# A change to a kernel

A Trainium2 kernel in raw Bass for eight cores. Each change is traced through the code before it is run; then its result is given, and at the end why.

## The inputs

From the reference program:

~~~python
D_MODEL = 1024
BATCH = 8
SEQ = 4096
DEPTH = 4
PLE_DIM = 256
CHUNK = 128
A_WIDTH = D_MODEL
A_GROUPS = 8
A_GROUP_DIM = A_WIDTH // A_GROUPS
B_HEAD_DIM = 64
B_HEADS = D_MODEL // (2 * B_HEAD_DIM)
B_WIDTH = B_HEADS * 2 * B_HEAD_DIM
Q_BLOCK = 128
EPS = 1e-6
NEG = -1e30
IN_WIDTHS = (A_WIDTH, A_WIDTH, A_WIDTH, B_WIDTH, B_WIDTH, B_WIDTH, B_WIDTH, D_MODEL, D_MODEL)
IN_TOTAL = sum(IN_WIDTHS)
SPLIT_POINTS = tuple(int(c) for c in np.cumsum(IN_WIDTHS)[:-1])
kernel_name = "hybrid_gmlp_diffattn_gated_block"
def setup_inputs(seed: int = 0) -> dict:
    key = jax.random.key(seed)
    ks = jax.random.split(key, 20)
    def nrm(k, shape, scale):
        return jax.random.normal(k, shape, jnp.float32) * scale
    return {
        "x": nrm(ks[0], (BATCH, SEQ, D_MODEL), 1.0),
        "p": nrm(ks[1], (DEPTH, BATCH, SEQ, PLE_DIM), 1.0),
        "norm_g": 1.0 + nrm(ks[2], (DEPTH, D_MODEL), 0.05),
        "w_in": nrm(ks[3], (DEPTH, D_MODEL, IN_TOTAL), D_MODEL ** -0.5),
        "a_ln_g": 1.0 + nrm(ks[4], (DEPTH, A_WIDTH), 0.05),
        "a_ln_b": nrm(ks[5], (DEPTH, A_WIDTH), 0.02),
        "a_ws": nrm(ks[6], (DEPTH, A_GROUPS, CHUNK, CHUNK), CHUNK ** -0.5),
        "a_bs": 1.0 + nrm(ks[7], (DEPTH, A_GROUPS, CHUNK), 0.05),
        "lam_q": nrm(ks[8], (DEPTH, 2, B_HEAD_DIM), 0.1),
        "lam_k": nrm(ks[9], (DEPTH, 2, B_HEAD_DIM), 0.1),
        "subln_g": 1.0 + nrm(ks[10], (DEPTH, 2 * B_HEAD_DIM), 0.05),
        "w_a_out": nrm(ks[11], (DEPTH, A_WIDTH, D_MODEL), A_WIDTH ** -0.5),
        "w_b_out": nrm(ks[12], (DEPTH, B_WIDTH, D_MODEL), B_WIDTH ** -0.5),
        "w_o": nrm(ks[13], (DEPTH, D_MODEL, D_MODEL), D_MODEL ** -0.5),
        "ple_norm_g": 1.0 + nrm(ks[14], (DEPTH, D_MODEL), 0.05),
        "w_ple": nrm(ks[15], (DEPTH, PLE_DIM, D_MODEL), PLE_DIM ** -0.5),
        "w_ple_gate": nrm(ks[16], (DEPTH, D_MODEL, D_MODEL), D_MODEL ** -0.5),
        "final_g": 1.0 + nrm(ks[17], (D_MODEL,), 0.05),
    }
~~~

## The kernel

This version passes the check below. Parts that the changes do not touch are left out, as marked.

~~~python
import math
import numpy as np
import concourse.bass as bass
import concourse.mybir as mybir
from concourse.bass_utils import run_bass_kernel_spmd
F32 = mybir.dt.float32
BF16 = mybir.dt.bfloat16
AF = mybir.ActivationFunctionType
ALU = mybir.AluOpType
AX = mybir.AxisListType
P = 128
D = 1024
NCH = 8
INW = 9216
PLE = 256
EPS = 1e-6
# ... lines 17 to 20 left out
class _Op:
    __slots__ = ("eng", "fn", "reads", "writes", "dkey", "deps", "sig", "event", "barrier")
    def __init__(self, eng, fn, reads, writes, dkey):
        self.eng = eng
        self.fn = fn
        self.reads = reads
        self.writes = writes
# ... lines 28 to 40 left out
    def op(self, eng, fn, reads=(), writes=(), dkey=None):
# ... lines 42 to 174 left out
class Arena:
    def __init__(self, nc, track, nbytes):
        self.n16 = nbytes // 2
        self.t = nc.alloc_sbuf_tensor("arena", [P, self.n16], BF16)
        self.off = 0
        self.top = 0
        self.track = track
    def alloc(self, key, nelem, dtype):
        n16 = nelem * (2 if dtype == F32 else 1)
        n16 = (n16 + 15) // 16 * 16
        assert self.off + n16 <= self.n16, f"arena overflow {key} {self.off + n16} > {self.n16}"
        ap = self.t[:, self.off:self.off + n16]
        self.track.place(key, self.off, self.off + n16)
        self.off += n16
        self.top = max(self.top, self.off)
        if dtype == F32:
            return ap.bitcast(F32)[:, 0:nelem]
        return ap[:, 0:nelem]
    def ring(self, key, count, nelem, dtype):
# ... lines 194 to 200 stand in the diff
    NHB = 8
    JT = TB // P
    HH = TB // 512
    NSLOT = NL * NB
    NWS = 5
    KTS = 4
    def din(name, shape, dt=F32):
        return nc.dram_tensor(name, shape, dt, kind="ExternalInput").ap()
    def dscr(name, shape, dt):
        return nc.dram_tensor(name, shape, dt, kind="Internal").ap()
    x_in = din("x", [S, D])
    p_in = din("p", [NL, S, PLE])
    norm_g = din("norm_g", [NL, D])
    w_in = din("w_in", [NL, D, INW])
    a_ln_g = din("a_ln_g", [NL, D])
    a_ln_b = din("a_ln_b", [NL, D])
# ... lines 217 to 225 left out
    w_ple = din("w_ple", [NL, PLE, D])
    w_ple_gate = din("w_ple_gate", [NL, D, D])
    final_g = din("final_g", [1, D])
    consts = din("consts", [P, 4 * P])
    out = nc.dram_tensor("out", [S, D], F32, kind="ExternalOutput").ap()
    WNAMES = (["v0", "v1", "u0", "u1", "vb0", "vb1", "k0", "k1", "q0", "q1", "zb0", "zb1", "z0", "z1",
               "gb0", "gb1", "ga0", "ga1"], ["a0", "a1"], ["b0", "b1", "o0", "o1", "pg0", "pg1"])
    WIDX = {nm: i for i, nm in enumerate(WNAMES[0] + WNAMES[1] + WNAMES[2])}
    WCOL = {"u": C_U, "v": C_VA, "z": C_ZA, "q": C_Q, "k": C_K, "vb": C_VB, "zb": C_ZB, "ga": C_GA, "gb": C_GB}
    WMAT = {"a": w_a_out, "b": w_b_out, "o": w_o, "pg": w_ple_gate}
    wbc = dscr("wbc", [NL, len(WIDX), P, 8 * 512], BF16)
    wb_ple = dscr("wb_ple", [NL, P, 2 * D], BF16)
    rwd = dscr("rwd", [NL, 8, P], F32)
    biasd = dscr("biasd", [NL, P, D], F32)
    wstd = dscr("wstd", [NL, P, D], BF16)
    xs = dscr("xs", [S, D], F32)
    QT = dscr("QT", [2, 8, P, S], BF16)
    KT = dscr("KT", [2, 8, P, S], BF16)
    VH = dscr("VH", [2, 8, P, NT, 130], BF16)
    ZBs = dscr("ZBs", [2, 8, P, S], BF16)
# ... lines 246 to 252 stand in the diff
    def DMA(out_ap, in_ap, reads, writes, dkey, q="sp", **kw):
        e = eng[q]
        T.op(q, lambda: e.dma_start(out=out_ap, in_=in_ap, **kw), reads, writes, dkey)
    def MM(out_ap, lhsT, rhs, start, stop, reads, writes):
        T.op("pe", lambda: pe.matmul(out_ap, lhsT=lhsT, rhs=rhs, start=start, stop=stop,
                                     skip_group_check=True), reads, writes)
    def TR(out_ap, in_ap, reads, writes):
        T.op("pe", lambda: pe.transpose(out_ap, in_ap, ident), list(reads) + ["ident"], writes)
    def ACT(out_ap, in_ap, func, reads, writes, scale=None, accum=None):
        kw = {}
        if scale is not None:
            kw["scale"] = scale
        if accum is not None:
            kw["accum_out"] = accum
        T.op("act", lambda: act.activation(out=out_ap, in_=in_ap, func=func, **kw), reads, writes)
    def RECIP(out_ap, in_ap, reads, writes):
        T.op("dve", lambda: dve.reciprocal(out=out_ap, in_=in_ap), reads, writes)
    def RSUM(out_ap, in_ap, reads, writes):
        T.op("dve", lambda: dve.tensor_reduce(out=out_ap, in_=in_ap, op=ALU.add, axis=AX.X), reads, writes)
    def TS(e, out_ap, in0, s1, s2, op0, op1, reads, writes):
        eo = eng[e]
        if op1 is None:
            T.op(e, lambda: eo.tensor_scalar(out=out_ap, in0=in0, scalar1=s1, scalar2=None, op0=op0),
                 reads, writes)
        else:
            T.op(e, lambda: eo.tensor_scalar(out=out_ap, in0=in0, scalar1=s1, scalar2=s2, op0=op0, op1=op1),
                 reads, writes)
    def STT(out_ap, in0, scalar, in1, op0, op1, reads, writes, accum=None):
        kw = {} if accum is None else {"accum_out": accum}
        T.op("dve", lambda: dve.scalar_tensor_tensor(out=out_ap, in0=in0, scalar=scalar, in1=in1,
                                                     op0=op0, op1=op1, **kw), reads, writes)
    def TT(e, out_ap, in0, in1, op, reads, writes):
        eo = eng[e]
        T.op(e, lambda: eo.tensor_tensor(out=out_ap, in0=in0, in1=in1, op=op), reads, writes)
    def COPY(e, out_ap, in_ap, reads, writes):
        if e == "act":
            ACT(out_ap, in_ap, AF.Copy, reads, writes)
        else:
            eo = eng[e]
            T.op(e, lambda: eo.tensor_copy(out=out_ap, in_=in_ap), reads, writes)
# ... lines 293 to 301 stand in the diff
    mmin = ar.alloc("mmin", 2 * P, BF16)
    mmin2 = mmin.rearrange("p (m q) -> p m q", m=2)
    neghalf = ar.alloc("neghalf", 16, F32)
    fgB = ar.alloc("fgB", D, F32)
    gB = ar.alloc("gB", D, F32)
    plgB = ar.alloc("plgB", D, F32)
    biasT = ar.alloc("biasT", D, F32)
    WsT = ar.alloc("WsT", D, BF16)
    lngc = ar.alloc("lngc", 8 * NL, F32)
    sgcol = ar.alloc("sgcol", NL, F32)
    neglam = ar.alloc("neglam", NL, F32)
    wplS = ar.alloc("wplS", 2 * D, BF16)
    wplS3 = wplS.rearrange("p (c n) -> p c n", c=2)
    wslots = ar.ring("wsl", NWS, 8 * 512, BF16)
    kv_mark = ar.off
    ktB = ar.ring("kt", 2, S, BF16)
    vB = ar.ring("v", 2, NT * 130, BF16)
# ... lines 319 to 325 stand in the diff
    rsB = ar.ring("rsB", 6, 8, F32)
    r_mark = ar.off
    vhat = ar.alloc("vhat", JT * D, BF16)
    ar.off = r_mark
    thga = ar.alloc("thga", 8 * TB, BF16)
    ar.off = r_mark
    mgT = ar.alloc("mgT", 8 * TB, BF16)
    vhat3 = vhat.rearrange("p (j d) -> p j d", j=JT)
# ... lines 334 to 336 left out
    hT = ar.alloc("hT", 8 * TB, BF16)
    ar.off = r_mark
    ob = ar.alloc("ob", 8 * TB, BF16)
# ... lines 340 to 342 left out
    gu = ar.alloc("gu", 8 * TB, BF16)
    ar.off = r_mark
    x1r = ar.ring("x1", 4, D, F32)
    gu3 = gu.rearrange("p (c t) -> p c t", c=8)
    r_mark = ar.off
    gv = ar.ring("gv", 2, D, F32)
    ar.off = r_mark
    thb = ar.ring("thb", 2, TB, BF16)
    gya = ar.ring("gya", 2, TB, BF16)
    r_mark = ar.off
    hpT = ar.ring("hpT", 2, D, BF16)
    pTt = ar.ring("pTt", 2, 2 * P, BF16)
    thp = ar.ring("thp", 2, 512, BF16)
    tC = ar.ring("tC", 1, 512, F32)
    pt_f = ar.ring("pt_f", 2, PLE, F32)
    pt_b = ar.ring("pt_b", 2, PLE, BF16)
    r_end = ar.off
    ar.off = r_mark
    thz = ar.ring("thz", 2, 512, BF16)
    s2z = ar.ring("s2z", 2, 512, BF16)
# ... lines 363 to 370 stand in the diff
    stt_ = ar.ring("stt", 2, 20, F32)
    cnt = {}
    def nxt(name, mod):
# ... lines 374 to 381 stand in the diff
    ws_tok = ar.alloc("ws_tok", D, F32)
    rwB = ar.alloc("rwB", D, F32)
    bsB = ar.alloc("bsB", D, F32)
    ws_b = ar.alloc("ws_b", D, BF16)
    biasP = ar.alloc("biasP", D, F32)
    wstP = ar.alloc("wstP", D, BF16)
# ... lines 388 to 393 left out
    ar.off = late_off
    def wsrc(l, nm):
        stem, half = nm[:-1], int(nm[-1])
# ... lines 397 to 400 left out
    def cast_ops(l):
        for nm in WNAMES[0] + WNAMES[1] + WNAMES[2]:
            dst = wbc[l, WIDX[nm]].rearrange("p (c n) -> c p n", c=8)
            src = wsrc(l, nm).rearrange("(c p) n -> c p n", p=P)
            yield lambda dst=dst, src=src, nm=nm: DMA(
                dst, src, [], [("wb", l, nm)], ("cast", WIDX[nm]), q="pool", max_dma_last_dim=4096)
        dst = wb_ple[l].rearrange("p (c n) -> c p n", c=2)
# ... lines 408 to 418 left out
    def w_load():
        i = wst["load"]
        if i < len(worder):
            wst["load"] += 1
            l, nm = worder[i]
# ... lines 424 to 432 left out
    def layer_spatial(l):
        DMA(biasT, biasd[l], [("biasd", l)], ["biasT"], "k_biasT")
# ... lines 435 to 438 left out
    def prologue():
        DMA(cst_f, consts, [], ["cst_f"], "k_cst")
        COPY("dve", ident, cst_f[:, 0:P], ["cst_f"], ["ident"])
        for m in range(2):
            COPY("dve", mmin2[:, m, :], cst_f[:, P:2 * P], ["cst_f"], ["mmin"])
        MEMSET("dve", neghalf, -0.5, ["neghalf"])
        tril01 = cst_f[:, 2 * P:3 * P]
        DMA(fgB, final_g[0, :].partition_broadcast(P), [], ["fgB"], "k_fg")
        ws3 = ws_tok.rearrange("p (g s) -> p g s", g=8)
        for l in range(NL):
# ... lines 449 to 455 stand in the diff
            DMA(lnbc, a_ln_b[l].rearrange("(g c) -> c g", c=P), [], ["lnbc"], "k_lnb", allow_slow_non_contiguous=True)
            TS("dve", lnbc, lnbc, 0.5, None, ALU.mult, None, ["lnbc"], ["lnbc"])
            DMA(lq, lam_q[l, :].partition_broadcast(P), [], ["lq"], "k_lq")
            DMA(lk, lam_k[l, :].partition_broadcast(P), [], ["lk"], "k_lk")
            TT("dve", lq, lq, lk, ALU.mult, ["lq", "lk"], ["lq"])
# ... lines 461 to 463 left out
            TT("dve", ng, lexp[:, 1:2], lexp[:, 0:1], ALU.subtract, ["lexp"], ["neglam"])
            TS("dve", ng, ng, -li, None, ALU.add, None, ["neglam"], ["neglam"])
            DMA(ws3, a_ws[l].rearrange("g t s -> t g s"), [], ["ws_tok"], "k_ws")
            for g in range(8):
                TT("dve", ws3[:, g, :], ws3[:, g, :], tril01, ALU.mult, ["ws_tok", "cst_f"], ["ws_tok"])
# ... lines 469 to 471 left out
            COPY("dve", ws_b, ws_tok, ["ws_tok"], ["ws_b"])
            b = dbank()
            for g in range(8):
                TR(psb16(b)[:, g * P:(g + 1) * P], ws_b[:, g * P:(g + 1) * P], ["ws_b"], [("ps", b)])
            COPY("dve", wstP, psb16(b), [("ps", b)], ["wstP"])
# ... lines 477 to 479 left out
            TS("dve", bsB, bsB, 0.5, None, ALU.mult, None, ["bsB"], ["bsB"])
            for g in range(8):
                gs = slice(g * P, (g + 1) * P)
                STT(biasP[:, gs], rwB[:, gs], lnbc[:, g:g + 1], bsB[:, gs], ALU.mult, ALU.add,
                    ["rwB", "bsB", "lnbc"], ["biasP"])
            DMA(biasd[l], biasP, ["biasP"], [("biasd", l)], "k_biasd")
        layer_params(0)
        layer_spatial(0)
        layer_ple(0)
    def group8(b, lhs, rhs, reads):
        for k in range(8):
# ... lines 491 to 516 stand in the diff
        COPY("act", hT3[:, :, j * P:(j + 1) * P], psb16(b).rearrange("p (c t) -> p c t", c=8),
             [("ps", b)], [("hT", j)])
# ... lines 519 to 531 stand in the diff
            ti = j % 2
            st = stt_[ti]
            for hh in range(2):
                wr, w3 = wv[hh]
                b = dbank()
                run(group8(b, lambda k: hT3[:, k, j * P:(j + 1) * P], lambda k: w3[:, k, :], [("hT", j), wr]))
                ACT(gv[ti][:, hh * 512:(hh + 1) * 512], ps[:, b, :], AF.Gelu, [("ps", b)], [("gv", ti, hh)])
                T.op("dve", lambda o=st[:, hh * 6:(hh + 1) * 6], i_=gv[ti][:, hh * 512:(hh + 1) * 512]:
# ... lines 540 to 555 stand in the diff
            wr, w3 = w_take(l, f"u{i}")
            for c4 in range(4):
                ct = i * 4 + c4
                for hh in range(HH):
                    b = dbank()
                    run(group8(b, lambda k: w3[:, k, c4 * P:(c4 + 1) * P],
                               lambda k: hT3[:, k, hh * 512:(hh + 1) * 512], hres[hh] + [wr]))
                    ACT(gu3[:, ct, hh * 512:(hh + 1) * 512], ps[:, b, :], AF.Gelu, [("ps", b)], [("gu", ct, hh)])
            w_load()
        yield 0.0
        wvb = [w_take(l, "vb0"), w_take(l, "vb1")]
        for j in range(JT):
            vi = nxt("vst", 2)
            v3 = vst[vi].rearrange("p (h e) -> p h e", e=130)
            MEMSET("pool", v3[:, :, 128:130], 1.0, [("vst", vi)])
            for hh in range(2):
                wr, w3 = wvb[hh]
                b = dbank()
                yield from group8(b, lambda k: hT3[:, k, j * P:(j + 1) * P], lambda k: w3[:, k, :], [("hT", j), wr])
                COPY("dve", v3[:, 4 * hh:4 * hh + 4, 0:128], ps[:, b, :].rearrange("p (h e) -> p h e", h=4),
                     [("ps", b)], [("vst", vi)])
            g = blk * JT + j
            DMA(VH[par, :, :, g, :].rearrange("h p e -> p h e"), v3, [("vst", vi)], [("VH", par, g)],
# ... lines 579 to 581 left out
        def chan(nm):
            for i in range(2):
                wr, w3 = w_take(l, f"{nm}{i}")
                for c4 in range(4):
                    ct = i * 4 + c4
                    for hh in range(HH):
                        b = dbank()
                        yield from group8(b, lambda k: w3[:, k, c4 * P:(c4 + 1) * P],
                                          lambda k: hT3[:, k, hh * 512:(hh + 1) * 512], hres[hh] + [wr])
                        yield (ct, hh, b)
                w_load()
        for nm, dst in (("k", KT), ("q", QT)):
            si = 0
            for r in chan(nm):
                if not isinstance(r, tuple):
                    yield r
# ... lines 598 to 649 stand in the diff
                if not isinstance(r, tuple):
                    yield r
# ... lines 652 to 665 stand in the diff
        for r in chan("ga"):
            if not isinstance(r, tuple):
                yield r
                continue
            ct, hh, b = r
            ACT(thga3[:, ct, hh * 512:(hh + 1) * 512], ps[:, b, :], AF.Tanh, [("ps", b)], [("thga", ct, hh)], scale=0.5)
    def A_out(s):
        l, blk = divmod(s, NB)
        par = l % 2
        t0 = blk * TB
        for i in range(2):
# ... lines 677 to 683 stand in the diff
                    yield from group8(b, lambda k: w3[:, k, c4 * P:(c4 + 1) * P], lambda k: gu3[:, k, hs],
                                      [("gu", k, hh) for k in range(8)] + [wr])
                    STT(stg[si][:, hs], thga3[:, ct, hs], 1.0, ps[:, b, :], ALU.add, ALU.mult,
                        [("thga", ct, hh), ("ps", b)], [("stg", si)])
                DMA(GAYA[par, ct, :, t0:t0 + TB], stg[si], [("stg", si)], [("gyT", par, ct, blk)],
                    ("stg", si), q="pool")
            w_load()
    ob_ready = {}
    def load_ob(s):
        l, blk = divmod(s, NB)
        par = l % 2
        t0 = blk * TB
        for hh in range(HH):
            DMA(ob3[:, :, hh * 512:(hh + 1) * 512],
                OBT[par].rearrange("c p t -> p c t")[:, :, t0 + hh * 512:t0 + (hh + 1) * 512],
                [("obT", par, c, blk) for c in range(8)], [("ob", hh)], ("ob", hh))
        ob_ready[s] = True
    def C_main(s, s_next):
        l, blk = divmod(s, NB)
        par = l % 2
        t0 = blk * TB
# ... lines 705 to 712 left out
        for i in range(2):
            wr, w3 = w_take(l, f"b{i}")
            for c4 in range(4):
                ct = i * 4 + c4
                bi = ct % 2
                for hh in range(HH):
                    hs = slice(hh * 512, (hh + 1) * 512)
                    b = dbank()
                    yield from group8(b, lambda k: w3[:, k, c4 * P:(c4 + 1) * P], lambda k: ob3[:, k, hs],
                                      [("ob", hh), wr])
                    mg = mgT3[:, ct, hs]
                    STT(mg, thb[bi][:, hs], 1.0, ps[:, b, :], ALU.add, ALU.mult, [("thb", bi), ("ps", b)],
                        [("mgT", ct, hh)])
                    TT("dve", mg, mg, gya[bi][:, hs], ALU.add, [("mgT", ct, hh), ("gya", bi)], [("mgT", ct, hh)])
                if ct + 2 < 8:
                    load_gates(ct + 2)
            w_load()
        wo = [w_take(l, "o0"), w_take(l, "o1")]
        wg = [w_take(l, "pg0"), w_take(l, "pg1")]
# ... lines 732 to 738 stand in the diff
        def O(j):
            xi = j % 4
            sc = ssC[xi]
            ti = j % 2
            xr = xc.pop(j)
            for hh in range(2):
                wr, w3 = wo[hh]
                hs = slice(hh * 512, (hh + 1) * 512)
                b = dbank()
                yield from group8(b, lambda k: mgT3[:, k, j * P:(j + 1) * P], lambda k: w3[:, k, :],
                                  [("mgT", k, j // 4) for k in range(8)] + [wr])
                STT(x1r[xi][:, hs], ps[:, b, :], 0.5, xt[xr][:, hs], ALU.mult, ALU.add,
# ... lines 751 to 761 stand in the diff
            b = dbank()
            for c in range(8):
                TR(psb16(b)[:, c * P:(c + 1) * P], xn[ni][:, c * P:(c + 1) * P], [("xn", ni)], [("ps", b)])
            COPY("act", hpT[ti], psb16(b), [("ps", b)], [("hpT", ti)])
            yield 0.45
            b = dbank()
            for c in range(2):
                TR(psb16(b)[:, c * P:(c + 1) * P], pt_b[ti][:, c * P:(c + 1) * P], [("pt_b", ti)], [("ps", b)])
            COPY("act", pTt[ti], psb16(b)[:, 0:2 * P], [("ps", b)], [("pTt", ti)])
        def G(j):
            ti = j % 2
            xi = j % 4
            g = blk * JT + j
            sc = ssC[xi]
            hp3 = hpT[ti].rearrange("p (c t) -> p c t", c=8)
            pT3 = pTt[ti].rearrange("p (c t) -> p c t", c=2)
            for hh in range(2):
                wr, w3 = wg[hh]
                hs = slice(hh * 512, (hh + 1) * 512)
                b = dbank()
                yield from group8(b, lambda k: hp3[:, k, :], lambda k: w3[:, k, :], [("hpT", ti), wr])
                hi = nxt("thp", 2)
                ACT(thp[hi], ps[:, b, :], AF.Tanh, [("ps", b)], [("thp", hi)], scale=0.5)
# ... lines 785 to 808 stand in the diff
                    load_x(it + 1)
            if it == JT - 1:
                w_load()
# ... lines 812 to 823 stand in the diff
    COST_C = 48 * 1.728 + 16 * 0.43 + 8 * 0.45
    COST_A = 16 * 8 * 1.728 + 16 * 0.23
    def dense(s):
        if s >= 0:
            yield from A_out(s)
        if s >= 1:
            yield from C_main(s - 1, s + 1 if s + 1 < NSLOT else None)
        if (s + 1) % NB == 0 and s + 1 < NSLOT and s >= 0:
            pass
        if s + 1 < NSLOT:
            yield from A_main(s + 1, s >= 1)
# ... lines 835 to 843 left out
    steps = []
    for s in range(NSLOT):
        blk = s % NB
        for h in range(NHB):
            for qj in range(JT):
                qt = blk * JT + qj
                for k0 in range(0, qt + 1, KTS):
                    steps.append((s, h, qj, k0, min(KTS, qt + 1 - k0)))
    NS = len(steps)
    assert NS % 2 == 0
    def load_head(s, h):
        l, blk = divmod(s, NB)
        par = l % 2
        i = h % 2
        t0 = blk * TB
        n = (blk + 1) * TB
        nk = (blk + 1) * JT
# ... lines 861 to 873 left out
    def serve_heads():
        while wanted and wanted[0][0] in qkv_done:
            loaded.add(wanted[0])
            load_head(*wanted.pop(0))
    def emit_S(n):
        if n >= NS:
            return
        s, h, qj, k0, nk = steps[n]
# ... lines 882 to 884 left out
        for j in range(nk):
            for m in range(2):
                rows = slice(m * 64, (m + 1) * 64)
                MM(ps[:, sb + m, j * P:(j + 1) * P], ktB[i][rows, (k0 + j) * P:(k0 + j + 1) * P],
                   qB[i][rows, qj * P:(qj + 1) * P], True, True, [("kt", i), ("q", i)], [("ps", sb + m)])
    def emit_EXP(n):
        if n >= NS:
            return
# ... lines 893 to 902 stand in the diff
    def emit_PV(n):
        s, h, qj, k0, nk = steps[n]
        l = s // NB
        par = l % 2
        blk = s % NB
# ... lines 908 to 919 stand in the diff
        ei = nxt("rsB", 6)
        rs = rsB[ei]
# ... lines 922 to 929 stand in the diff
        STT(of, O3[:, 1, 0:P], rs[:, 2:3], of, ALU.mult, ALU.add, [("oS", ki), ("rs2", ei), ("o_f", fi)],
# ... lines 931 to 943 stand in the diff
            STT(onB[oi], psb16(b), sgcol[:, l:l + 1], zbB[i], ALU.mult, ALU.mult, [("ps", b), "sgcol", ("zb", i)],
                res)
            t0 = blk * TB
            DMA(OBT[par, h, :, t0:t0 + TB], onB[oi], res, [("obT", par, h, blk)], ("ost", oi), q="pool")
            need_head(s, h + 2)
            if h == NHB - 1:
                load_ob(s)
        deferred.append((n + 1, part2))
        if qj == JT - 1:
            deferred.append((n + 3, finish))
    def run_deferred(upto):
        deferred.sort(key=lambda d: d[0])
        while deferred and deferred[0][0] <= upto:
            deferred.pop(0)[1]()
    casts = []
    for l in range(1, NL):
        casts.append(list(cast_ops(l)))
# ... lines 961 to 965 left out
    run(dense(-1))
    need_head(0, 0)
    need_head(0, 1)
    emit_S(0)
# ... lines 970 to 975 stand in the diff
        if blk == 1 and l > 0:
            layer_ple(l)
        if blk == NB - 1 and l + 1 < NL:
            layer_params(l + 1)
            layer_spatial(l + 1)
        mine = [i for i in range(n, NS) if steps[i][0] == s]
        weight = [0.45 * steps[i][4] / KTS + 0.12 * steps[i][4] / 2 + 0.1 for i in mine]
# ... lines 983 to 985 left out
        st = {"done": 0.0, "w": 0.0, "end": False}
        def pull(target):
            while not st["end"] and st["done"] < target:
                try:
                    st["done"] += next(gen)
                except StopIteration:
                    st["end"] = True
        todo = casts[l] if l < len(casts) and blk < max(NB - 1, 1) else []
        nslots = max(NB - 1, 1)
        share = todo[blk * len(todo) // nslots:(blk + 1) * len(todo) // nslots] if todo else []
        ci = 0
        npairs = len(mine) // 2
        for p in range(npairs):
            a = n
            w2 = weight[2 * p] + weight[2 * p + 1]
            while ci < len(share) and ci * npairs <= p * len(share):
                share[ci]()
                ci += 1
# ... lines 1004 to 1015 stand in the diff
        while ci < len(share):
# ... lines 1017 to 1025 stand in the diff
    return nc, T
def make_consts():
    c = np.zeros((P, 4 * P), np.float32)
    c[:, 0:P] = np.eye(P, dtype=np.float32)
    k = np.arange(P)[:, None]
# ... lines 1031 to 1036 left out
def _get_program(S, NL):
    key = (S, NL)
    if key not in _PROG_CACHE:
        _PROG_CACHE[key] = build_program(S, NL)
    return _PROG_CACHE[key][0]
def make_in_maps(x, p, norm_g, w_in, a_ln_g, a_ln_b, a_ws, a_bs, lam_q, lam_k, subln_g,
                 w_a_out, w_b_out, w_o, ple_norm_g, w_ple, w_ple_gate, final_g, n_cores):
    f = lambda a: np.ascontiguousarray(np.asarray(a, dtype=np.float32))
    NL = w_in.shape[0]
# ... lines 1046 to 1061 left out
def kernel(x, p, norm_g, w_in, a_ln_g, a_ln_b, a_ws, a_bs, lam_q, lam_k, subln_g,
           w_a_out, w_b_out, w_o, ple_norm_g, w_ple, w_ple_gate, final_g):
    x = np.asarray(x)
    B, S, _ = x.shape
    NL = np.asarray(w_in).shape[0]
# ... lines 1067 to 1072 left out
~~~

## The check

Each version is built for the chip and then run in the instruction-level simulator with its race detector on. The run must end, and the outputs must be finite and agree with the reference within bounds. A version can fail by a data race, a semaphore race, a deadlock, NaN or inf, wrong values, a read of memory that it has not written, or a refusal by the build. The simulator fills memory that was never written with NaN and refuses most reads of bytes that still belong to an earlier tile.

## Change 1, to the kernel above

~~~diff
--- before.py
+++ after.py
@@ -194,7 +194,7 @@
         return [self.alloc((key, i), nelem, dtype) for i in range(count)]
 def build_program(S, NL, TB=1024, last_final=True):
     assert S % TB == 0 and TB == 1024
-    nc = bass.Bass("TRN2", target_bir_lowering=False)
+    nc = bass.Bass("TRN2", target_bir_lowering=False, dynamic_dma_scratch_size=8192)
     T = Tracker(nc)
     NT = S // P
     NB = S // TB
@@ -246,7 +246,7 @@
     THB = dscr("THB", [2, 8, P, S], BF16)
     GAYA = dscr("GAYA", [2, 8, P, S], BF16)
     OBT = dscr("OBT", [2, 8, P, S], BF16)
-    ar = Arena(nc, T, 212832)
+    ar = Arena(nc, T, 221024)
     ps = nc.alloc_psum_tensor("ps", [P, 8, 512], F32)
     eng = T.eng_obj
     pe, act, dve, pool, sp = eng["pe"], eng["act"], eng["dve"], eng["pool"], eng["sp"]
@@ -293,9 +293,9 @@
     def MEMSET(e, ap, val, writes):
         eo = eng[e]
         T.op(e, lambda: eo.memset(ap, val), (), writes)
-    def rsqrt_pool(out_ap, in_ap, mul, add, tmp_ap, reads, writes, tmpres):
-        TS("pool", tmp_ap, in_ap, mul, add, ALU.mult, ALU.add, reads, [tmpres])
-        TT("pool", out_ap, tmp_ap, neghalf[:, 0:tmp_ap.shape[1]], ALU.pow, [tmpres, "neghalf"], writes)
+    def rsqrt_pool(out_ap, in_ap, add, reads, writes):
+        TS("pool", out_ap, in_ap, add, None, ALU.add, None, reads, writes)
+        TT("pool", out_ap, out_ap, neghalf[:, 0:out_ap.shape[1]], ALU.pow, list(writes) + ["neghalf"], writes)
     def psb16(b):
         return ps[:, b, :].bitcast(BF16)
     ident = ar.alloc("ident", P, BF16)
@@ -319,7 +319,7 @@
     kv_end = ar.off
     qB = ar.ring("q", 2, TB, BF16)
     zbB = ar.ring("zb", 2, TB, BF16)
-    pT = ar.ring("pT", 3, 1024, BF16)
+    pT = ar.ring("pT", 4, 1024, BF16)
     oS = ar.ring("oS", 2, 260, F32)
     o_f = ar.ring("o_f", 3, P, F32)
     onB = ar.ring("onB", 2, 8 * P, BF16)
@@ -363,8 +363,8 @@
     t1 = ar.ring("t1", 1, 512, F32)
     vst = ar.ring("vst", 2, 8 * 130, BF16)
     ar.off = max(r_end, ar.off)
-    stg = ar.ring("stg", 2, TB, BF16)
-    xt = ar.ring("xt", 3, D, F32)
+    stg = ar.ring("stg", 3, TB, BF16)
+    xt = ar.ring("xt", 4, D, F32)
     xn = ar.ring("xn", 3, D, BF16)
     ssA = ar.ring("ssA", 4, 4, F32)
     ssC = ar.ring("ssC", 4, 8, F32)
@@ -374,8 +374,40 @@
         v = cnt.get(name, 0)
         cnt[name] = v + 1
         return v % mod
+    stamp = {4: -4, 5: -3, 6: -2, 7: -1}
+    obank = {"b": 4, "t": 0}
+    def tick(b):
+        stamp[b] = obank["t"]
+        obank["t"] += 1
+        return b
+    pending = []
+    held = set()
+    busy = set()
+    def pick():
+        taken = busy | {obank["b"]}
+        if not [b for b in stamp if b not in taken and b not in held]:
+            flush()
+        return min((b for b in stamp if b not in taken and b not in held), key=lambda b: stamp[b])
     def dbank():
-        return 5 + nxt("dbank", 3)
+        busy.clear()
+        b = tick(pick())
+        busy.add(b)
+        return b
+    def side_bank():
+        return tick(pick())
+    def next_obank():
+        new = pick()
+        tick(obank["b"])
+        obank["b"] = tick(new)
+    def lag(fn, *banks):
+        pending.append(fn)
+        held.update(banks)
+    def flush():
+        todo = list(pending)
+        pending.clear()
+        held.clear()
+        for fn in todo:
+            fn()
     late_off = ar.off
     ar.off = kv_mark
     cst_f = ar.alloc("cst_f", 4 * P, F32)
@@ -449,7 +481,7 @@
             li = lambda_init(l)
             sg = sgcol[:, l:l + 1]
             DMA(sg, subln_g[l, :].rearrange("(p o) -> p o", o=1), [], ["sgcol"], "k_sg")
-            TS("dve", sg, sg, (1.0 - li) * 0.5, None, ALU.mult, None, ["sgcol"], ["sgcol"])
+            TS("dve", sg, sg, (1.0 - li) * 0.5 * math.sqrt(P), None, ALU.mult, None, ["sgcol"], ["sgcol"])
             lg = lngc[:, l * 8:(l + 1) * 8]
             DMA(lg, a_ln_g[l].rearrange("(g c) -> c g", c=P), [], ["lngc"], "k_lng", allow_slow_non_contiguous=True)
             TS("dve", lg, lg, 0.5, None, ALU.mult, None, ["lngc"], ["lngc"])
@@ -491,26 +523,33 @@
             MM(ps[:, b, :], lhs(k), rhs(k), k == 0, k == 7, reads, [("ps", b)])
             if k == 3:
                 yield 0.864
+        flush()
         yield 0.864
     qkv_done = set()
     hres = [[("hT", j) for j in range(4 * hh, 4 * hh + 4)] for hh in range(2)]
     def xsrc(l):
         return x_in if l == 0 else xs
     xslots = {}
-    def T1a(s, j):
+    xload = {}
+    def T1x(s, j):
         l, b = divmod(s, NB)
         g = b * JT + j
-        xi = nxt("xt", 3)
+        xi = nxt("xt", 4)
+        xload[j] = xi
+        DMA(xt[xi], xsrc(l)[g * P:(g + 1) * P, :], [("xs", g)] if l else [], [("xt", xi)], ("xt", xi))
+    def T1a(j):
+        xi = xload.pop(j)
         ni = nxt("xn", 3)
         ai = nxt("ssA", 4)
-        xslots[j] = ni
+        xslots[j] = (xi, ni, ai)
+        ACT(xn[ni], xt[xi], AF.Square, [("xt", xi)], [("xn", ni), ("ssA", ai)], accum=ssA[ai][:, 0:1], scale=D ** -0.5)
+        rsqrt_pool(ssA[ai][:, 1:2], ssA[ai][:, 0:1], EPS, [("ssA", ai)], [("rstdA", ai)])
+    def T1n(j):
+        xi, ni, ai = xslots[j]
         sA = ssA[ai]
-        DMA(xt[xi], xsrc(l)[g * P:(g + 1) * P, :], [("xs", g)] if l else [], [("xt", xi)], ("xt", xi))
-        ACT(xn[ni], xt[xi], AF.Square, [("xt", xi)], [("xn", ni), ("ssA", ai)], accum=sA[:, 0:1])
-        rsqrt_pool(sA[:, 1:2], sA[:, 0:1], 1.0 / D, EPS, sA[:, 2:3], [("ssA", ai)], [("rstdA", ai)], ("tmpA", ai))
         STT(xn[ni], xt[xi], sA[:, 1:2], gB, ALU.mult, ALU.mult, [("xt", xi), ("rstdA", ai), "gB"], [("xn", ni)])
     def T1b(j):
-        ni = xslots.pop(j)
+        ni = xslots.pop(j)[1]
         b = dbank()
         for c in range(8):
             TR(psb16(b)[:, c * P:(c + 1) * P], xn[ni][:, c * P:(c + 1) * P], [("xn", ni)], [("ps", b)])
@@ -519,13 +558,24 @@
     def run(gen):
         for _ in gen:
             pass
+    def z_tail(l, g, hs, gs, hh, b, by, zi):
+        STT(s2z[zi], thz[zi], 1.0, ps[:, b, :], ALU.add, ALU.mult, [("thz", zi), ("ps", b)], [("s2z", zi)])
+        STT(t1[0].rearrange("p (j t) -> p j t", j=4), ps[:, by, :].rearrange("p (j t) -> p j t", j=4),
+            lngc[:, l * 8 + g:l * 8 + g + 1], biasT[:, gs].unsqueeze(1).to_broadcast([P, 4, P]),
+            ALU.mult, ALU.add, [("ps", by), "lngc", "biasT"], [("t1", 0)])
+        TT("dve", gu3[:, g, hs], gu3[:, g, hs], s2z[zi], ALU.mult, [("gu", g, hh), ("s2z", zi)], [("gu", g, hh)])
+        TT("dve", gu3[:, g, hs], t1[0], gu3[:, g, hs], ALU.mult, [("t1", 0), ("gu", g, hh)], [("gu", g, hh)])
     def A_main(s, t1_done):
         l, blk = divmod(s, NB)
         par = l % 2
         t0 = blk * TB
         if not t1_done:
-            T1a(s, 0)
-            T1a(s, 1)
+            T1x(s, 0)
+            T1x(s, 1)
+            T1x(s, 2)
+            T1a(0)
+            T1a(1)
+            T1n(0)
             T1b(0)
         wv = [w_take(l, "v0"), w_take(l, "v1")]
         for j in range(JT):
@@ -540,16 +590,21 @@
                      dve.bn_stats(out=o, in_=i_), [("gv", ti, hh)], [("st6", ti, hh)])
             T.op("dve", lambda o=st[:, 12:14], i_=st[:, 0:12]: dve.bn_aggr(out=o, in_=i_),
                  [("st6", ti, 0), ("st6", ti, 1)], [("mv", ti)])
-            rsqrt_pool(st[:, 14:15], st[:, 13:14], 1.0, EPS, st[:, 15:16], [("mv", ti)], [("rstdV", ti)], ("tmpV", ti))
+            rsqrt_pool(st[:, 14:15], st[:, 13:14], EPS, [("mv", ti)], [("rstdV", ti)])
             if not t1_done:
                 if j + 1 < JT:
+                    T1n(j + 1)
                     T1b(j + 1)
+                if j + 3 < JT:
+                    T1x(s, j + 3)
                 if j + 2 < JT:
-                    T1a(s, j + 2)
-            STT(st[:, 16:17], st[:, 12:13], -1.0, st[:, 14:15], ALU.mult, ALU.mult,
-                [("mv", ti), ("rstdV", ti)], [("nmr", ti)])
-            TS("dve", vhat3[:, j, :], gv[ti], st[:, 14:15], st[:, 16:17], ALU.mult, ALU.add,
-               [("gv", ti, 0), ("gv", ti, 1), ("rstdV", ti), ("nmr", ti)], [("vhat", j)])
+                    T1a(j + 2)
+            def tail(ti=ti, st=st, j=j):
+                STT(st[:, 16:17], st[:, 12:13], -1.0, st[:, 14:15], ALU.mult, ALU.mult,
+                    [("mv", ti), ("rstdV", ti)], [("nmr", ti)])
+                TS("dve", vhat3[:, j, :], gv[ti], st[:, 14:15], st[:, 16:17], ALU.mult, ALU.add,
+                   [("gv", ti, 0), ("gv", ti, 1), ("rstdV", ti), ("nmr", ti)], [("vhat", j)])
+            lag(tail)
         w_load()
         w_load()
         for i in range(2):
@@ -598,52 +653,48 @@
                     continue
                 ct, hh, b = r
                 if hh == 0:
-                    si = nxt("stg", 2)
+                    si = nxt("stg", 3)
                 COPY("dve", stg[si][:, hh * 512:(hh + 1) * 512], ps[:, b, :], [("ps", b)], [("stg", si)])
                 if hh == HH - 1:
                     DMA(dst[par, ct, :, t0:t0 + TB], stg[si], [("stg", si)], [(nm + "T", par, ct, blk)],
                         ("stg", si), q="pool")
-        for nm, dst in (("zb", ZBs),):
-            si = 0
-            for r in chan(nm):
-                if not isinstance(r, tuple):
-                    yield r
-                    continue
-                ct, hh, b = r
-                if hh == 0:
-                    si = nxt("stg", 2)
+        si = 0
+        for r in chan("zb"):
+            if not isinstance(r, tuple):
+                yield r
+                continue
+            ct, hh, b = r
+            if hh == 0:
+                si = nxt("stg", 3)
+            hi = nxt("thz", 2)
+            ACT(thz[hi], ps[:, b, :], AF.Tanh, [("ps", b)], [("thz", hi)], scale=0.5)
+            def tail(ct=ct, hh=hh, b=b, si=si, hi=hi):
                 sl = stg[si][:, hh * 512:(hh + 1) * 512]
-                if nm == "gb":
-                    ACT(sl, ps[:, b, :], AF.Tanh, [("ps", b)], [("stg", si)], scale=0.5)
-                else:
-                    hi = nxt("thz", 2)
-                    ACT(thz[hi], ps[:, b, :], AF.Tanh, [("ps", b)], [("thz", hi)], scale=0.5)
-                    STT(sl, thz[hi], 1.0, ps[:, b, :], ALU.add, ALU.mult, [("thz", hi), ("ps", b)], [("stg", si)])
+                STT(sl, thz[hi], 1.0, ps[:, b, :], ALU.add, ALU.mult, [("thz", hi), ("ps", b)], [("stg", si)])
                 if hh == HH - 1:
-                    DMA(dst[par, ct, :, t0:t0 + TB], stg[si], [("stg", si)], [(nm + "T", par, ct, blk)],
+                    DMA(ZBs[par, ct, :, t0:t0 + TB], stg[si], [("stg", si)], [("zbT", par, ct, blk)],
                         ("stg", si), q="pool")
-        qkv_done.add(s)
+            lag(tail, b)
         for r in chan("z"):
             if not isinstance(r, tuple):
                 yield r
                 continue
             g, hh, b = r
+            qkv_done.add(s)
             zi = nxt("thz", 2)
             ACT(thz[zi], ps[:, b, :], AF.Tanh, [("ps", b)], [("thz", zi)], scale=0.5)
-            STT(s2z[zi], thz[zi], 1.0, ps[:, b, :], ALU.add, ALU.mult, [("thz", zi), ("ps", b)], [("s2z", zi)])
             hs = slice(hh * 512, (hh + 1) * 512)
             gs = slice(g * P, (g + 1) * P)
+            held.add(b)
             by = dbank()
             for jj in range(4):
                 j = 4 * hh + jj
                 MM(ps[:, by, jj * P:(jj + 1) * P], vhat3[:, j, gs], WsT[:, gs], True, True,
                    [("vhat", j), "WsT"], [("ps", by)])
             yield 0.23
-            STT(t1[0].rearrange("p (j t) -> p j t", j=4), ps[:, by, :].rearrange("p (j t) -> p j t", j=4),
-                lngc[:, l * 8 + g:l * 8 + g + 1], biasT[:, gs].unsqueeze(1).to_broadcast([P, 4, P]),
-                ALU.mult, ALU.add, [("ps", by), "lngc", "biasT"], [("t1", 0)])
-            TT("dve", gu3[:, g, hs], gu3[:, g, hs], s2z[zi], ALU.mult, [("gu", g, hh), ("s2z", zi)], [("gu", g, hh)])
-            TT("dve", gu3[:, g, hs], t1[0], gu3[:, g, hs], ALU.mult, [("t1", 0), ("gu", g, hh)], [("gu", g, hh)])
+            def tail(g=g, hs=hs, gs=gs, hh=hh, b=b, by=by, zi=zi):
+                z_tail(l, g, hs, gs, hh, b, by, zi)
+            lag(tail, b, by)
         for nm, dst in (("gb", THB),):
             si = 0
             for r in chan(nm):
@@ -652,14 +703,9 @@
                     continue
                 ct, hh, b = r
                 if hh == 0:
-                    si = nxt("stg", 2)
+                    si = nxt("stg", 3)
                 sl = stg[si][:, hh * 512:(hh + 1) * 512]
-                if nm == "gb":
-                    ACT(sl, ps[:, b, :], AF.Tanh, [("ps", b)], [("stg", si)], scale=0.5)
-                else:
-                    hi = nxt("thz", 2)
-                    ACT(thz[hi], ps[:, b, :], AF.Tanh, [("ps", b)], [("thz", hi)], scale=0.5)
-                    STT(sl, thz[hi], 1.0, ps[:, b, :], ALU.add, ALU.mult, [("thz", hi), ("ps", b)], [("stg", si)])
+                ACT(sl, ps[:, b, :], AF.Tanh, [("ps", b)], [("stg", si)], scale=0.5)
                 if hh == HH - 1:
                     DMA(dst[par, ct, :, t0:t0 + TB], stg[si], [("stg", si)], [(nm + "T", par, ct, blk)],
                         ("stg", si), q="pool")
@@ -677,7 +723,7 @@
             wr, w3 = w_take(l, f"a{i}")
             for c4 in range(4):
                 ct = i * 4 + c4
-                si = nxt("stg", 2)
+                si = nxt("stg", 3)
                 for hh in range(HH):
                     hs = slice(hh * 512, (hh + 1) * 512)
                     b = dbank()
@@ -732,7 +778,7 @@
         xc = {}
         def load_x(j):
             g = blk * JT + j
-            xc[j] = nxt("xt", 3)
+            xc[j] = nxt("xt", 4)
             DMA(xt[xc[j]], xsrc(l)[g * P:(g + 1) * P, :], [("xs", g)] if l else [], [("xt", xc[j])], ("xt", xc[j]))
             DMA(pt_f[j % 2], p_in[l, g * P:(g + 1) * P, :], [], [("pt_f", j % 2)], ("ptf", j % 2))
         xn_of = {}
@@ -751,11 +797,15 @@
                     [("ps", b), ("xt", xr)], [("x1", xi)])
             ni = nxt("xn", 3)
             xn_of[j] = ni
-            ACT(xn[ni], x1r[xi], AF.Square, [("x1", xi)], [("xn", ni), ("ssc", xi)], accum=sc[:, 0:1])
-            rsqrt_pool(sc[:, 1:2], sc[:, 0:1], 1.0 / D, EPS, sc[:, 2:3], [("ssc", xi)], [("rstdC", xi)], ("tmpC", xi))
+            ACT(xn[ni], x1r[xi], AF.Square, [("x1", xi)], [("xn", ni), ("ssc", xi)], accum=sc[:, 0:1], scale=D ** -0.5)
+            rsqrt_pool(sc[:, 1:2], sc[:, 0:1], EPS, [("ssc", xi)], [("rstdC", xi)])
+            COPY("dve", pt_b[ti], pt_f[ti], [("pt_f", ti)], [("pt_b", ti)])
+        def N(j):
+            xi = j % 4
+            sc = ssC[xi]
+            ni = xn_of[j]
             STT(xn[ni], x1r[xi], sc[:, 1:2], plgB, ALU.mult, ALU.mult, [("x1", xi), ("rstdC", xi), "plgB"],
                 [("xn", ni)])
-            COPY("dve", pt_b[ti], pt_f[ti], [("pt_f", ti)], [("pt_b", ti)])
         def Hh(j):
             ti = j % 2
             ni = xn_of.pop(j)
@@ -785,24 +835,37 @@
                 b = dbank()
                 for k in range(2):
                     MM(ps[:, b, :], pT3[:, k, :], wplS3[:, k, hs], k == 0, k == 1, [("pTt", ti), "wplS"], [("ps", b)])
-                STT(tC[0], thp[hi], 1.0, ps[:, b, :], ALU.add, ALU.mult, [("thp", hi), ("ps", b)], [("tC", 0)])
-                STT(x1r[xi][:, hs], tC[0], 0.5, x1r[xi][:, hs], ALU.mult, ALU.add, [("tC", 0), ("x1", xi)],
-                    [("x1", xi)])
+                def tail(hi=hi, b=b, hs=hs):
+                    STT(tC[0], thp[hi], 1.0, ps[:, b, :], ALU.add, ALU.mult, [("thp", hi), ("ps", b)], [("tC", 0)])
+                    STT(x1r[xi][:, hs], tC[0], 0.5, x1r[xi][:, hs], ALU.mult, ALU.add, [("tC", 0), ("x1", xi)],
+                        [("x1", xi)])
+                lag(tail, b)
                 yield 0.43
+            lag(lambda: G_end(j))
+        def G_end(j):
+            xi = j % 4
+            g = blk * JT + j
+            sc = ssC[xi]
             if not is_last:
                 DMA(xs[g * P:(g + 1) * P, :], x1r[xi], [("x1", xi)], [("xs", g)], ("x2", xi), q="pool")
             elif not last_final:
                 DMA(out[g * P:(g + 1) * P, :], x1r[xi], [("x1", xi)], [], ("x2", xi), q="pool")
             else:
-                yi = nxt("xt", 3)
-                ACT(xt[yi], x1r[xi], AF.Square, [("x1", xi)], [("xt", yi), ("ssf", xi)], accum=sc[:, 3:4])
-                rsqrt_pool(sc[:, 4:5], sc[:, 3:4], 1.0 / D, EPS, sc[:, 5:6], [("ssf", xi)], [("rstdF", xi)],
-                           ("tmpF", xi))
-                STT(xt[yi], x1r[xi], sc[:, 4:5], fgB, ALU.mult, ALU.mult, [("x1", xi), ("rstdF", xi), "fgB"],
-                    [("xt", yi)])
-                DMA(out[g * P:(g + 1) * P, :], xt[yi], [("xt", yi)], [], ("yo", yi), q="pool")
+                yi = nxt("xt", 4)
+                ACT(xt[yi], x1r[xi], AF.Square, [("x1", xi)], [("xt", yi), ("ssf", xi)], accum=sc[:, 3:4],
+                    scale=D ** -0.5)
+                rsqrt_pool(sc[:, 4:5], sc[:, 3:4], EPS, [("ssf", xi)], [("rstdF", xi)])
+                def last():
+                    STT(xt[yi], x1r[xi], sc[:, 4:5], fgB, ALU.mult, ALU.mult, [("x1", xi), ("rstdF", xi), "fgB"],
+                        [("xt", yi)])
+                    DMA(out[g * P:(g + 1) * P, :], xt[yi], [("xt", yi)], [], ("yo", yi), q="pool")
+                lag(last)
         load_x(0)
+        if s_next is not None:
+            T1x(s_next, 0)
         for it in range(JT + 2):
+            if 0 <= it - 1 < JT:
+                N(it - 1)
             if it < JT:
                 yield from O(it)
                 if it + 1 < JT:
@@ -812,12 +875,16 @@
                 w_load()
             if 0 <= it - 1 < JT:
                 yield from Hh(it - 1)
-            if s_next is not None and it >= 2:
-                T1a(s_next, it - 2)
+            if s_next is not None and it >= 1 and it - 1 < JT:
+                T1a(it - 1)
+                if it < JT:
+                    T1x(s_next, it)
             if 0 <= it - 2 < JT:
                 yield from G(it - 2)
-            if s_next is not None and it >= 2:
-                T1b(it - 2)
+            if s_next is not None and it >= 1 and it - 1 < JT:
+                T1n(it - 1)
+                T1b(it - 1)
+        flush()
         w_load()
         w_load()
     COST_A_OUT = 16 * 1.728
@@ -893,10 +960,18 @@
         s, h, qj, k0, nk = steps[n]
         qt = (s % NB) * JT + qj
         sb = 2 * (n % 2)
-        pi = n % 3
+        pi = n % 4
         w = nk * P
         p3 = pT[pi].rearrange("p (m q) -> p m q", m=2)
         ACT(p3[:, :, 0:w], ps[:, sb:sb + 2, 0:w], AF.Exp, [("ps", sb), ("ps", sb + 1)], [("pT", pi)], scale=0.125)
+    def emit_MASK(n):
+        if n >= NS:
+            return
+        s, h, qj, k0, nk = steps[n]
+        qt = (s % NB) * JT + qj
+        pi = n % 4
+        w = nk * P
+        p3 = pT[pi].rearrange("p (m q) -> p m q", m=2)
         if k0 + nk == qt + 1:
             TT("dve", p3[:, :, w - P:w], p3[:, :, w - P:w], mmin2, ALU.min, [("pT", pi), "mmin"], [("pT", pi)])
     deferred = []
@@ -908,12 +983,15 @@
         qt = blk * JT + qj
         i = h % 2
         v3 = vB[i].rearrange("p (k e) -> p k e", e=130)
-        pi = n % 3
+        pi = n % 4
         p3 = pT[pi].rearrange("p (m q) -> p m q", m=2)
+        if k0 == 0:
+            next_obank()
+        ob_ = obank["b"]
         for j in range(nk):
             for m in range(2):
-                MM(ps[:, 4, m * 130:m * 130 + 129], p3[:, m, j * P:(j + 1) * P], v3[:, k0 + j, 0:129],
-                   k0 + j == 0 and m == 0, k0 + j == qt, [("pT", pi), ("v", i)], [("ps", 4)])
+                MM(ps[:, ob_, m * 130:m * 130 + 129], p3[:, m, j * P:(j + 1) * P], v3[:, k0 + j, 0:129],
+                   k0 + j == 0 and m == 0, k0 + j == qt, [("pT", pi), ("v", i)], [("ps", ob_)])
         if k0 + nk < qt + 1:
             return
         ki = nxt("oS", 2)
@@ -922,8 +1000,8 @@
         fi = nxt("o_f", 3)
         of = o_f[fi]
         O3 = oS[ki].rearrange("p (m e) -> p m e", m=2)
-        COPY("dve", O3[:, :, 0:129], ps[:, 4, 0:260].rearrange("p (m e) -> p m e", m=2)[:, :, 0:129],
-             [("ps", 4)], [("oS", ki)])
+        COPY("dve", O3[:, :, 0:129], ps[:, ob_, 0:260].rearrange("p (m e) -> p m e", m=2)[:, :, 0:129],
+             [("ps", ob_)], [("oS", ki)])
         RECIP(rs[:, 0:2], O3[:, :, 128], [("oS", ki)], [("rs", ei)])
         TT("dve", rs[:, 2:3], rs[:, 1:2], neglam[:, l:l + 1], ALU.mult, [("rs", ei), "neglam"], [("rs2", ei)])
         TS("dve", of, O3[:, 0, 0:P], rs[:, 0:1], None, ALU.mult, None, [("oS", ki), ("rs", ei)], [("o_f", fi)])
@@ -931,13 +1009,13 @@
             [("o_f", fi)])
         STT(O3[:, 0, 0:P], of, 1.0, of, ALU.mult, ALU.mult, [("o_f", fi)], [("oS", ki), ("ssq", ei)],
             accum=rs[:, 3:4])
-        rsqrt_pool(rs[:, 4:5], rs[:, 3:4], 1.0 / P, EPS, rs[:, 5:6], [("ssq", ei)], [("rstdO", ei)], ("tmpO", ei))
+        rsqrt_pool(rs[:, 4:5], rs[:, 3:4], P * EPS, [("ssq", ei)], [("rstdO", ei)])
         oi = h % 2
         def part2():
             TS("dve", onB[oi][:, qj * P:(qj + 1) * P], of, rs[:, 4:5], None, ALU.mult, None,
                [("o_f", fi), ("rstdO", ei)], [("onB", oi, qj)])
         def finish():
-            b = dbank()
+            b = side_bank()
             for j in range(JT):
                 TR(psb16(b)[:, j * P:(j + 1) * P], onB[oi][:, j * P:(j + 1) * P], [("onB", oi, j)], [("ps", b)])
             res = [("onB", oi, j) for j in range(JT)]
@@ -970,6 +1048,7 @@
     emit_S(1)
     emit_EXP(0)
     emit_EXP(1)
+    emit_MASK(0)
     n = 0
     for s in range(NSLOT):
         l, blk = divmod(s, NB)
@@ -1004,12 +1083,14 @@
             emit_S(a + 2)
             emit_S(a + 3)
             emit_EXP(a + 2)
+            emit_MASK(a + 1)
+            emit_EXP(a + 3)
             pull(dtotal * (st["w"] + w2 / 2) / total)
             emit_PV(a)
-            emit_EXP(a + 3)
             st["w"] += w2
             pull(dtotal * st["w"] / total)
             emit_PV(a + 1)
+            emit_MASK(a + 2)
             run_deferred(a + 1)
             serve_heads()
             n += 2
@@ -1017,9 +1098,12 @@
             share[ci]()
             ci += 1
         pull(1e9)
+        flush()
     run_deferred(NS * 10)
     for _ in C_main(NSLOT - 1, None):
         pass
+    flush()
+    flush()
     T.barrier()
     T.finalize()
     T.sbuf_top = ar.top * 2
~~~

### Trace

1. Hunks in order:
- `Bass(...)` gains `dynamic_dma_scratch_size=8192`, and the arena goes from 212832 to 221024 bytes.
- `rsqrt_pool` drops its temporary.
- `pT` goes 3→4, `stg` 2→3, `xt` 3→4.
- `dbank` becomes a stamp allocator over banks 4..7, with `busy`, `held`, `pending`, `lag`, `flush`.
- `sgcol` gains `sqrt(P)`.
- `group8` flushes at its end.
- `T1a` splits into `T1x`, `T1a`, `T1n`.
- The v, zb, z and G tails are lagged, and `qkv_done.add` moves.
- `C_main` gets `N`, `G_end` and a new T1 schedule.
- `emit_MASK` is split off; the PV bank rotates; `finish` uses `side_bank`.
- The driver is reordered and flushes.

2. Space. Before: 212832 + 16384 (the Trainium skill's SBUF page gives 16 KiB of scratch) = 229216. After: 221024 + 8192 = 229216, under 229376 (224 KiB). Rings grow by pT 1024·2 = 2048, stg 2048 and xt 4096, together 8192, which is exactly the arena growth. Does the halved scratch starve a Pool DMA? A cast has 8·128 = 1024 rows of 512 elements; its outer dim 8 gives 128 rows per engine. At 16 bytes each, 1024 descriptors are 16 KiB, against 16 partitions · 8192 = 128 KiB per ring. `wb_ple` and the VH store have no more rows. Ring management itself is not printed.

3. Arithmetic. `Square` with scale 1024^-0.5 = 1/32 accumulates the mean of squares; adding EPS and raising to -0.5 equals the old formula. For V, var+EPS is the same. For O, (sum + P·EPS)^-0.5 = rstd/sqrt(P), and `sgcol` carries the factor back. The two Pool ops run in SBUF on one [P,1] column; the second lists `writes` among its reads, so the in-place dependence is declared, as `tmpres` was. Columns 1, 4 and 14 are distinct from the inputs 0, 3 and 13.

4. Bank picker: can a live bank be handed out? During a group8 yield `busy={b}`, `obank` is excluded, and `held` has at most two banks, z's b and by. With z pending, all four may be taken; `pick` then calls `flush`, which emits `z_tail`, clears `held`, and two banks come free. The readers are emitted before the bank is rewritten, so `("ps", b)` orders them.

5. z is the delicate case: `held.add(b)` stands with no pending function. A flush there would lose b. After group8's flush pending is empty; `by = dbank()` clears busy, leaving taken={ob}, held={b}, two candidates and no flush. At `yield 0.23` taken={by,ob}, held={b}: one candidate, say 7. A `next_obank` takes 7 and releases the old one, so a second call in the same pair and a `side_bank` each find one. No forced flush occurs.

6. PV accumulation. `obank["b"]` changes only at `k0 == 0`, after the previous query tile's COPY was emitted. Start is set only for j=0, m=0. The Trainium skill's PSUM page says this clears bits for the whole bank, so m=1 without start overwrites columns 130..258. No other group lives there, since pick excludes it. Stale bits from dense matmuls are cleared by that same start.

7. EXP/MASK. Before the loop: EXP 0, EXP 1, MASK 0. a=0: EXP 2, MASK 1, EXP 3, PV 0, PV 1, MASK 2. a=2: EXP 4 into pT 0 (PV 0 emitted), MASK 3, EXP 5 into pT 1 (PV 1 emitted), PV 2, PV 3. The last pair's calls return at n>=NS. Each PV follows its mask. S(a+2) rewrites banks whose EXP(a) was emitted earlier.

8. Lagged closures. The v, zb, z and G tails bind loop values by default arguments; `G_end(j)` uses the parameter of its own generator. Tail i is flushed at the end of the next group8, before the next ACT writes `thz`/`thp`, so rings of two suffice. v tail 7 flushes in the first u group, ahead of z reading `vhat`.

9. `qkv_done.add(s)` now follows the first z tuple. That tuple comes after group8's flush, so the last zb store to `ZBs` is emitted before any `load_head` of the slot.

10. `C_main` rings, with final output. xt: L0=0, X0=1, L1=2, L2=3, X1=slot 0 (L0 consumed in O(0)), L3=slot 1 (X0 consumed by T1n(0) at it=1), X2=slot 2. At it=3, G_end(0) takes slot 3 (L2 consumed in O(2)), L4 slot 0 (X1 done at it=2), X3 slot 1 after O(3). Middle trips repeat with three allocations. At the tail, X7 is allocated at it=7; at it=8 G(6)'s flush takes the next slot while X7 awaits T1n(7): different slots. it=9 takes another, and the closing flush the fourth, with no load after it.
xn: O(it)=m, T1a(it-1)=m+1, O(it+1)=m+2, T1a(it)=m+3 reuses m after Hh(it). `T1x(s_next, it)` runs for 0..7, each before its `T1a`.

11. Do the earlier T1x loads read an unwritten `xs`? With S=4096, NB=4; s+1=4 pairs with C_main(2), and block 0 of that layer was stored in C_main(0). Closed.

12. Ends. C_main flushes after G(7), and this may lag `last()`; the driver flushes once more per slot, and two flushes precede `T.barrier()`. `last` reads x1, fgB and sc, and its output DMA reads the xt slot that it wrote. The final output DMA is emitted. `biasT` and `lngc` readers are emitted before `layer_spatial(l+1)`, through the flush at the end of the next group8.

13. Cycles: every dependency points to an earlier emitted op, lagged ones included, since T.op runs at flush time. The extra DMA keys (one stg, one xt, one yo) are few against the 256 semaphores on the core, of which some are reserved; the exact count rests on unseen Tracker lines.

14. Weighing. No fault is met in the traced places. The riskiest new access is z's bank b read in `z_tail` after a yield; it is closed by `held.add(b)` together with the single free candidate of step 5. The remaining doubt is the halved descriptor scratch and unseen Tracker handling. The forecast is that the version passes.

Verdict before the run: it passes the check (chance of passing: 85 in 100).

### Result

The version passed the check. It also gave the right result on a Trainium2 chip.

## Why change 1 passed

A near version failed with a data race:

~~~text
PsumBankConflict: PSUM bank conflict (core 0): DVE READ(ps) and the earlier Activation READ(ps) both use PSUM bank 7, partitions 0-31, and nothing orders them: the earlier instruction is Activation instruction #236 and engine DVE is only synchronized with Activation instructions through #235.
Prior Instruction I-6466 : ACT Activation out=[dt.bfloat16@arena_set+90112:[[110512, 128], [1, 512]]] in=[dt.float32@ps_set+3584:[[4096, 128], [1, 512]], 0, 0.5, 0] func=ActivationFunctionType.Tanh  update:S[prog_act]++1
[cut]
~~~

From that version to this one:

~~~diff
--- before.py
+++ after.py
@@ -381,17 +381,30 @@
         obank["t"] += 1
         return b
+    pending = []
+    held = set()
+    busy = set()
+    def pick():
+        taken = busy | {obank["b"]}
+        if not [b for b in stamp if b not in taken and b not in held]:
+            flush()
+        return min((b for b in stamp if b not in taken and b not in held), key=lambda b: stamp[b])
     def dbank():
-        return tick(min((b for b in stamp if b != obank["b"]), key=lambda b: stamp[b]))
+        busy.clear()
+        b = tick(pick())
+        busy.add(b)
+        return b
+    def side_bank():
+        return tick(pick())
     def next_obank():
-        old = obank["b"]
-        new = min((b for b in stamp if b != old), key=lambda b: stamp[b])
-        tick(old)
+        new = pick()
+        tick(obank["b"])
         obank["b"] = tick(new)
-    pending = []
-    def lag(fn):
+    def lag(fn, *banks):
         pending.append(fn)
+        held.update(banks)
     def flush():
         todo = list(pending)
         pending.clear()
+        held.clear()
         for fn in todo:
             fn()
@@ -662,5 +675,5 @@
                     DMA(ZBs[par, ct, :, t0:t0 + TB], stg[si], [("stg", si)], [("zbT", par, ct, blk)],
                         ("stg", si), q="pool")
-            lag(tail)
+            lag(tail, b)
         for r in chan("z"):
             if not isinstance(r, tuple):
@@ -673,4 +686,5 @@
             hs = slice(hh * 512, (hh + 1) * 512)
             gs = slice(g * P, (g + 1) * P)
+            held.add(b)
             by = dbank()
             for jj in range(4):
@@ -681,5 +695,5 @@
             def tail(g=g, hs=hs, gs=gs, hh=hh, b=b, by=by, zi=zi):
                 z_tail(l, g, hs, gs, hh, b, by, zi)
-            lag(tail)
+            lag(tail, b, by)
         for nm, dst in (("gb", THB),):
             si = 0
@@ -826,5 +840,5 @@
                     STT(x1r[xi][:, hs], tC[0], 0.5, x1r[xi][:, hs], ALU.mult, ALU.add, [("tC", 0), ("x1", xi)],
                         [("x1", xi)])
-                lag(tail)
+                lag(tail, b)
                 yield 0.43
             lag(lambda: G_end(j))
@@ -1002,5 +1016,5 @@
                [("o_f", fi), ("rstdO", ei)], [("onB", oi, qj)])
         def finish():
-            b = dbank()
+            b = side_bank()
             for j in range(JT):
                 TR(psb16(b)[:, j * P:(j + 1) * P], onB[oi][:, j * P:(j + 1) * P], [("onB", oi, j)], [("ps", b)])
~~~

The change leaves PSUM results unread longer. In z, the Tanh is issued at once but `z_tail` reads `b` and `by` only at the next flush, while the driver can call `next_obank` and `finish` at any yield.

Four banks rotate, and `pick` excludes `busy`, the output bank and `held`. `held.add(b)`, `lag(tail, b, by)` and `side_bank` keep unread banks out. If none is left, `flush` issues the late readers before the bank is rewritten, so `("ps", b)` orders them.

The near version's `dbank` excluded only `obank["b"]`. Its stamps do not know that a tail is pending. After `finish` or `next_obank` took the third bank, a later group could get a bank whose tail was pending. The tail's DVE read waits for its own Tanh through `thz`, but not for the next Tanh on the same bank.

That fits the message: a Tanh with scale 0.5 at `ps_set+3584` (7·512, bank 7) is #236, and DVE is synchronized through #235. Its output, `arena_set+90112`, is `thz[1]` by the printed allocations with S = 4096 and NL = 4, so the Tanh belongs to zb or z and not to G, which writes `thp`. That the DVE instruction is a pending tail of zb or z is likely only; an unread bank handed out at a yield before its Tanh is another path. The rule, that two engines may not read one bank and quadrant at once, is in the message and the PSUM page.

The trace in hindsight. Steps 4 and 5 decided it: they treat the pending tails' banks and find one candidate left at `yield 0.23`, with no forced flush that could lose b. Recounted: 221024 + 8192 = 229216; ring growth 2048 + 2048 + 4096 = 8192; the xt walk gives slots 0, 1, 2, 3, 0, 1, 2, then 3 for `G_end(0)`. Steps 2 and 13 rested partly on left-out Tracker lines and unprinted descriptor-ring handling. The simulator pass, together with the right result on the chip, settles for this program the halved scratch and the extra DMA keys.

To carry over. When PSUM readers are deferred while another generator allocates banks at yields, check that every unread bank is excluded from every allocator until its last reader is emitted, and that a forced flush cannot drop a bank whose reader is not yet queued.
